# A change to a kernel

A Trainium2 kernel in raw Bass. Each change is traced through the code before it is run; then its result is given, and at the end why.

## The inputs

From the reference program:

~~~python
D_MODEL = 1024
BATCH = 1
SEQ = 512
DEPTH = 1
CTX_LEN = 256
GRID_W = 64
HEAD_DIM = 128
N_Q_HEADS = D_MODEL // HEAD_DIM
N_KV_HEADS = N_Q_HEADS // 4
GQA_GROUP = N_Q_HEADS // N_KV_HEADS
ROPE_AXIS_DIM = HEAD_DIM // 2
ROPE_THETA = 10000.0
Q_BLOCK = 128
CONV_DIM = D_MODEL
CONV_WIDTH = 31
PEER_HEADS = 8
PEER_N_KEYS = 128
PEER_EXPERTS = PEER_N_KEYS * PEER_N_KEYS
PEER_TOPK = 16
PEER_KEY_DIM = 256
PEER_HALF = PEER_KEY_DIM // 2
PEER_CHUNK = 128
N_MOD = 6
EPS = 1e-6
Q_W = N_Q_HEADS * HEAD_DIM
KV_W = N_KV_HEADS * HEAD_DIM
IN_SPLITS = (Q_W, Q_W + KV_W, Q_W + 2 * KV_W, Q_W + 2 * KV_W + 2 * CONV_DIM, Q_W + 2 * KV_W + 2 * CONV_DIM + D_MODEL)
IN_W = IN_SPLITS[-1] + D_MODEL
HEAD_DIM_2 = 64
MOBA_HEADS = D_MODEL // 128
MOBA_WIDTH = MOBA_HEADS * HEAD_DIM_2
DIFF_HEADS = D_MODEL // 256
DIFF_QK_WIDTH = DIFF_HEADS * 2 * HEAD_DIM_2
DIFF_VDIM = 2 * HEAD_DIM_2
DIFF_WIDTH = DIFF_HEADS * DIFF_VDIM
MIX_WIDTH = MOBA_WIDTH + DIFF_WIDTH
MOBA_BLOCK = 256
def setup_inputs(seed=0):
    out = dict(first_inputs(seed))
    for name, value in second_inputs(seed + 1).items():
        if name != "x":
            out[name + "_2"] = value
    return out
def setup_inputs(seed=0):
    import zlib
    import numpy as np
    out = dict(_drawn_inputs(seed))
    spreads = {}
    factors = {'ctx': 4.842,
     'b_mod': 3.986,
     'norm1_g': 3.053,
     'q_norm_g': 8.0,
     'k_norm_g': 8.0,
     'conv_b': 8.0,
     'conv_ln_g': 2.921,
     'conv_ln_b': 8.0,
     'norm_g_2': 4.241,
     'moba_q_norm_2': 8.0,
     'moba_k_norm_2': 8.0,
     'diff_q_norm_2': 7.897,
     'diff_k_norm_2': 8.0,
     'lambda_q1_2': 4.359,
     'lambda_k1_2': 3.419,
     'lambda_q2_2': 3.068,
     'lambda_k2_2': 8.0,
     'diff_subln_2': 24.776}
    for name, (base, spread) in spreads.items():
        noise = np.random.default_rng([zlib.crc32(name.encode()), seed]).standard_normal(out[name].shape)
        drawn = base * np.exp(spread * noise) if base else spread * noise
        out[name] = __import__('jax').numpy.asarray(drawn.astype(out[name].dtype))
    for name, factor in factors.items():
        out[name] = (out[name] * factor).astype(out[name].dtype)
    return out
~~~

## The kernel

This version passes the check below. Parts that the changes do not touch are left out, as marked.

~~~python
from collections import namedtuple
from contextlib import ExitStack
import numpy as np
import concourse.bass as bass
from concourse import mybir
F32 = mybir.dt.float32
F32R = mybir.dt.float32r
U32 = mybir.dt.uint32
ALU = mybir.AluOpType
ACT = mybir.ActivationFunctionType
AX = mybir.AxisListType.X
T = 512
# ... lines 13 to 16 left out
NRAW = 4
NRING = 5
MROW = 512
NG = 32
NPARK = 16
NT = 384
NGB = 7
NOH = 11
# ... lines 25 to 42 left out
def attention_jobs():
    jobs = [None] * 32
    for cb, n in zip(range(2, 8), (5, 10, 14, 19, 23, 28)):
        jobs[n], jobs[n + 1] = ("w_u", 8 + cb), ("w_u", cb)
    for m, n in zip(range(5, 16), (0, 2, 3, 8, 12, 13, 17, 18, 22, 26, 27)):
        jobs[n] = ("w_g", m)
    return jobs
EARLY = [("w_u", 8), ("w_u", 0), ("w_u", 9), ("w_u", 1)] + [("w_g", m) for m in range(5)]
def stream_plan():
    def mv(w, g):
# ... lines 53 to 61 stand in the diff
        for w, g in (("u", NPARK + m), ("v", m), ("v", NPARK + m)):
            p += [(w, 4 * g + j) for j in range(4)]
    for g in (0, 1, 2, 4, 5, 6, 3, 7):
        p += mv("w_in2", g)
    return p + mv("w_out2", 0) + mv("w_out2", 1)
PLAN = stream_plan()
CH = {key: n for n, key in enumerate(PLAN)}
RING = {}
for _n, _key in enumerate(PLAN):
    if _key[0] != "w_mod":
        RING[_n] = len(RING)
BY_RING = list(RING)
V_ORDER = [g for m in range(NPARK) for g in (m, NPARK + m)]
GATHERED = [0]
for _m in range(NPARK):
    for _n in range(12):
        _k = 2 if 4 <= _n < 8 else 1
        if _m == NPARK // 2 and _n < 4:
            _k = (0, 1, 1, 2)[_n]
        GATHERED.append(GATHERED[-1] + _k)
# ... lines 82 to 92 left out
def second_order():
    out = []
    kinds = [("m", n) for n in range(16)] + [("d", n) for n in range(16)]
    for n in range(36):
        if n >= 4:
            out.append((kinds[n - 4][0] + "C", kinds[n - 4][1]))
        if 3 <= n < 35:
            out.append((kinds[n - 3][0] + "B", kinds[n - 3][1], 0))
        if n < 32:
            out.append((kinds[n][0] + "A", kinds[n][1]))
        out += FILL.get(n, [])
        if 3 <= n < 19:
            out.append(("mB", n - 3, 1))
        if n in (32, 33, 34):
            out.append(("dD", n - 32))
    return out + [("dD", 3), ("dD", 4)]
SECOND = second_order()
def psum_plan():
    uses, n_full, n_free = {}, [0] * 8, [0] * 8
    def use(tag, b, reads=1, fulls=1):
        need = n_free[b]
        n_full[b] += fulls
        n_free[b] += reads
        uses[tag] = Use(b, n_full[b], need, n_free[b])
# ... lines 117 to 125 left out
    for n, key in enumerate(EARLY):
# ... lines 127 to 135 left out
    for n, job in enumerate(attention_jobs()):
        use(("t", n, 0), 4)
        use(("t", n, 1), 5)
        if n + 2 < 32:
            for i in range(2):
                use(("s", n + 2, i), 2 * (n % 2) + i)
        if job:
            use(("j", n), 6)
        if n >= 1 and (n - 1) % 2 == 1:
            use(("y", n - 1), 7, 2)
    use(("y", 31), 7, 2)
    use(("mu",), 4)
# ... lines 148 to 156 stand in the diff
    for k in range(8):
        use(("h2", k), k % 4)
    for i in range(2):
        use(("xt", i), 6 + i)
        use(("g2", i), 4 + i)
    for m in range(16):
        use(("pq", m), m % 4)
    for j in range(4 * NPARK):
        use(("pk", j), 4 + j % 2)
# ... lines 166 to 173 left out
    for g in range(NPARK, NG):
# ... lines 175 to 195 left out
        elif what in ("mA", "dA"):
# ... lines 197 to 199 left out
        elif what in ("mB", "dB"):
            use(("tp", what[0], n, step[2]), 2)
        elif what in ("mC", "dC"):
# ... lines 203 to 214 left out
def ring_plan():
    out, n_chunk = {}, 0
    def inner(n):
        nonlocal n_chunk
        n_chunk += 1
        out[n] = ("chunk", n_chunk)
    def last(key, tag):
        out[CH[key]] = (f"full{USES[tag].bank}", USES[tag].full)
    for n, key in enumerate(PLAN):
        w, i = key[0], key[1]
        if w == "w_mod":
# ... lines 226 to 233 left out
        elif w == "u":
            last(key, ("pk", i) if i < 4 * NPARK else ("du", i // 4, i % 4))
# ... lines 236 to 240 left out
        elif w in ("w_ao", "w_co", "w_o"):
            last(key, (w[2:] if w != "w_o" else "wo", i))
        elif w == "w_pq":
            last(key, ("pq", i))
        elif key in EARLY:
            last(key, ("e", EARLY.index(key)))
    for n, job in enumerate(attention_jobs()):
        if job:
            last(job, ("j", n))
    return out
USED = ring_plan()
# ... lines 252 to 258 stand in the diff
    _w = "lov" if _c in LOW_DVE else "lo"
    _n[_w] += 1
    LOW[_c] = (_w, _n[_w])
ROOTS = {name: n + 1 for n, name in enumerate(
    ["x", "ctx", "qn0", "qn1", "qn2", "kn", "qn3", "conv", "h20", "h21", "h22", "h23", "r1", "r2",
     "n0", "n1", "n2", "n3", "sub2", "sub3"])}
LOW_V = [1, 3, 5, 6, 7]
LOW_G = [0, 2, 4]
SIGNALS = (
    "vecs", "ident", "iota", "rows", "cos", "sin", "ctx", "x", "crow", "crow1", "modw0", "modw1", "modw2", "modw3", "modw4", "modw5", "modw6", "modw7",
    "raw0", "raw1", "raw2", "raw3", "pkg0", "pkg1", "pkg2", "sga", "sgc", "x1", "keys", "pk0", "pk1", "pk2",
    "wd0", "wd1", "early_g0", "early_w0", "early_w1",
    "ga0", "ga1", "ga2", "ga3", "ga4", "ga5", "ga6", "wg0", "wg1", "gt0", "fin_g", "mrow", "out",
    "hi", "lo", "lov", "chunk", "wmod",
    "var", "std",
    "dve", "ones", "cs", "xs", "neg", "pinv", "m1b", "m1c", "kn", "qn", "conv", "sub", "cn", "mg", "mRl", "cRv",
    "hcv", "hxv", "h2v", "h3v", "h2s", "top", "weigh", "oh", "prod", "prodl", "h3s", "yb", "xn",
    "neg2", "diag", "eid", "sp", "x2", "pmix", "mixd", "gated", "expin", "lamin",
# ... lines 277 to 283 stand in the diff
    with ctx:
        s = {n: ctx.enter_context(nc.semaphore("s_" + n)) for n in SIGNALS}
        for i in range(8):
            s[f"full{i}"] = ctx.enter_context(nc.semaphore(f"s_full{i}"))
        full = [s[f"full{i}"] for i in range(8)]
        free = [ctx.enter_context(nc.semaphore(f"s_free{i}")) for i in range(8)]
        bank = [ctx.enter_context(nc.psum_tensor(f"bank{i}", [128, 512], F32)) for i in range(8)]
        def at(name, kb, shape, dt=F32):
# ... lines 292 to 300 left out
        raw = at("raw", 8, [128, NRAW, 1024])
        Rh = at("Rh", 24, [128, NRING, 1024], F32R)
        Rl = at("Rl", 44, [128, NRING, 1024], F32R)
        XAh, XAl = at("XAh", 72, [128, 8, 512], F32R), at("XAl", 88, [128, 8, 512], F32R)
        XBh, XBl = at("XBh", 104, [128, 8, 512], F32R), at("XBl", 120, [128, 8, 512], F32R)
        XA, XB = (XAh, XAl), (XBh, XBl)
# ... lines 307 to 310 left out
        modw = [at(f"modw{i}", o, [128, 1024]) for i, o in enumerate(
# ... lines 312 to 329 left out
        pkg = [at(f"pkg{i}", FB + o, [128, 512]) for i, o in enumerate((58, 60, 34))]
        P1 = [at(f"P1_{i}", FB + o, [128, 768]) for i, o in enumerate((28, 31, 64))]
# ... lines 332 to 334 left out
        lt = [at(f"lt{i}", FB + 2 + 2 * i, [128, 512]) for i in range(4)]
# ... lines 336 to 361 left out
        pk = [at(f"pk{i}", FB + o, [128, NT]) for i, o in enumerate((34, 42, 68))]
# ... lines 363 to 367 left out
        ohA = at("ohA", FB + 60, [128, NOH, 128])
        ohB = at("ohB", FB + 65.5, [128, NOH, 128])
        ga = [at(f"ga{i}", o, [128, 1024])
              for i, o in enumerate((FB + 60, FB + 64, FB + 32, FB + 36, FB + 40, 128, 132))]
# ... lines 372 to 378 left out
        sq2 = [at(f"sq2_{i}", o, [128, 256]) for i, o in enumerate((FB + 70.5, 135))]
# ... lines 380 to 382 left out
        Pb = [at(f"Pb{i}", o, [128, 512]) for i, o in enumerate((FB + 62, FB + 64, FB + 66, FB + 68, 64, 66, 68, 70))]
# ... lines 384 to 411 left out
        JOB = {n: CH[job] for n, job in enumerate(jobs) if job}
        GATES = [("e", 4 + m) for m in range(5)] + [("j", n) for n, job in enumerate(jobs) if job and job[0] == "w_g"]
        GATE_OF = {n: int(job[1]) for n, job in enumerate(jobs) if job and job[0] == "w_g"}
# ... lines 415 to 417 left out
        for cb in range(8):
            for part, key in enumerate((("w_u", 8 + cb), ("w_u", cb))):
                GLU[cb, part] = ("e", EARLY.index(key)) if cb < 2 else ("j", jobs.index(key))
        def sync_program(e):
            made = 0
            def loads(upto):
                nonlocal made
                while made <= min(upto, len(PLAN) - 1):
                    n = made
                    if n >= NRAW:
                        if n - NRAW in MODS:
                            e.wait_ge(s["wmod"], MODS[n - NRAW])
                        else:
                            low, count = LOW[n - NRAW]
                            e.wait_ge(s[low], count)
                    e.dma_start(raw[:, n % NRAW, :], key_ap(PLAN[n])).then_inc(s[f"raw{n % NRAW}"], 16)
                    made += 1
# ... lines 435 to 444 left out
            for k in range(8):
                for i in range(2):
                    if k == 7 and i == 1:
                        e.wait_ge(s["ssq"], 4)
                    e.dma_start(modw[2 * k + i][:, :], a["w_mod"][8 * i + k]).then_inc(s[f"modw{k}"], 16)
                if k == 0:
                    e.dma_start(vecs[:, :], a["vecs"]).then_inc(s["vecs"], 16)
                if k in (1, 4):
                    loads(k // 4 * 2 + 1)
                if k == 3:
                    e.dma_start(cs[:, :, :], a["ctx"].rearrange("(b p) d -> p b d", p=128)).then_inc(s["ctx"], 16)
            e.wait_ge(s["ssq"], 6)
            e.dma_start(crow[:, 1, :], a["crow"][1].partition_broadcast(128)).then_inc(s["crow1"], 16)
            for n, key in enumerate(EARLY):
                loads(CH[key] + 4)
                if key[0] == "w_g":
                    store_gate(key[1])
            for n in range(32):
                if n in JOB:
# ... lines 464 to 470 stand in the diff
            e.dma_start(sga[:, :, :], gg[0:8].rearrange("m p t -> p m t")).then_inc(s["sga"], 16)
            loads(CH["w_ao", 7] + 1)
            e.dma_start(sgc[:, :, :], gg[8:16].rearrange("m p t -> p m t")).then_inc(s["sgc"], 16)
            loads(CH["w_o", 2])
# ... lines 475 to 482 stand in the diff
                loads(CH["u", j] + 4)
                store_parked(j)
            def load_weights(p, lo, hi, name):
                g = V_ORDER[p]
                e.dma_start(wg[p % 2][:, lo:hi, :], wd[lo:hi, :, 4 * g:4 * g + 4, :].rearrange("q i j t -> i q (j t)")
                            ).then_inc(s[name], 16)
            def load_parked(p, name):
                g = V_ORDER[p]
                e.dma_start(gt[0][:, :, :], gd[4 * g:4 * g + 4].rearrange("j p t -> p j t")).then_inc(s[name], 16)
            for q in range(12):
                loads(CH["u", 52 + q] + 4)
# ... lines 494 to 509 left out
            for m in range(NPARK):
                for j in range(4):
                    loads(CH["u", 4 * (NPARK + m) + j] + 4)
                for p in (2 * m + 2, 2 * m + 3):
                    if p < NG:
                        e.wait_ge(s["prod"], 4 * (p - 1))
                        load_weights(p, 0, 12, f"wg{p % 2}")
                        if p % 2 == 0:
                            if m == 0:
                                for sm, count in pk_stores(4 * NPARK):
# ... lines 520 to 522 left out
                    for j in range(4):
                        loads(CH["v", 4 * V_ORDER[p - 2] + j] + 4)
            loads(CH["v", 4 * NG - 1] + 4)
# ... lines 526 to 528 left out
            e.wait_ge(s["h3g"], 3)
            e.dma_start(mrow[:, :], a["mrow"]).then_inc(s["mrow"], 16)
            loads(len(PLAN) - 1)
# ... lines 532 to 538 left out
            for sm, count in pk_stores(4 * NPARK):
# ... lines 540 to 544 left out
        def tensor_program(e):
            def hold(tag):
                u = USES[tag]
                if u.need:
                    e.wait_ge(free[u.bank], u.need)
                return bank[u.bank], full[u.bank]
            def chunk(key):
                n = CH[key]
                low, count = LOW[n]
                e.wait_ge(s[low], count)
                r = RING[n] % NRING
                return Rh[:, r, :], Rl[:, r, :]
            def mm3(o, sh, sl, mh, ml, first, last):
                e.matmul(o, sh, mh, start=first, stop=False)
                e.matmul(o, sh, ml, start=False, stop=False)
                return e.matmul(o, sl, mh, start=False, stop=last)
# ... lines 561 to 565 left out
            def gemm_T(key, X, tag, ready=None, t0=0):
                hi, lo = chunk(key)
                o, done = hold(tag)
                for k in range(8):
                    if ready:
                        ready(k)
                    c = slice(k * 128, k * 128 + 128)
                    t = mm3(o[:, 0:T - t0], hi[:, c], lo[:, c], X[0][:, k, t0:T], X[1][:, k, t0:T], k == 0, k == 7)
                t.then_inc(done, 1)
            def gemm_tok_chunk(key, q, work, X_of, ready=None):
                hi, lo = chunk(key)
                for n, tag in enumerate(work):
                    X, tb = X_of[n]
                    if q == 0:
                        o, done = hold(tag)
                    else:
                        o, done = bank[USES[tag].bank], full[USES[tag].bank]
                    for kk in range(2):
# ... lines 584 to 586 left out
                        c = slice(kk * 512, kk * 512 + 512)
                        tok = slice(tb * 128, tb * 128 + 128)
                        t = mm3(o[:, :], X[0][:, k, tok], X[1][:, k, tok], hi[:, c], lo[:, c], k == 0, k == 7)
                    if q == 3:
                        t.then_inc(done, 1)
                    elif n == len(work) - 1:
                        t.then_inc(s["chunk"], 1)
            def turned(name, src, nb, ready):
                for k in range(8):
                    o, done = hold((name, k))
# ... lines 597 to 607 left out
            for g in range(2):
                for q in range(4):
                    gemm_tok_chunk(("w_qkv", g, q), q, [("q", g, tb) for tb in range(4)], [(XA, tb) for tb in range(4)],
                                   (lambda n, k: blocks("hx", k) if n == 0 else None) if g == 0 else None)
            turned("hc", cs, 2, cs_ready)
            for q in range(4):
                gemm_tok_chunk(("w_qkv", 2, q), q, [("v", n) for n in range(6)],
                               [(XA, tb) for tb in range(4)] + [(XB, tb) for tb in range(2)],
                               lambda n, k: blocks("hc", k) if n == 4 else None)
            for n, key in enumerate(EARLY):
                gemm_T(key, XA, ("e", n))
            for h in range(2):
                for i, n0, nn in ((0, 0, 4), (1, 4, 2)):
                    o, done = hold(("kT", h, i))
# ... lines 622 to 627 left out
            for h in range(8):
                o, done = hold(("qT", h))
# ... lines 630 to 634 left out
            def scores1(n):
# ... lines 636 to 639 left out
                for i, c0, w in ((0, 0, 512), (1, 512, 256)):
                    o, done = hold(("s", n, i))
                    e.matmul(o[:, 0:w], qT[:, h, qb * 128:(qb + 1) * 128], kT[:, h // 4, c0:c0 + w],
                             start=True, stop=True).then_inc(done, 1)
            def turn1(n):
                for i, k0, nk in ((0, 0, 4), (1, 4, 2)):
                    o, done = hold(("t", n, i))
# ... lines 647 to 652 left out
            def values1(n):
                h, half = n // 4, (n % 4) // 2
                o, done = hold(("y", n))
# ... lines 656 to 663 left out
            for n, job in enumerate(jobs):
# ... lines 665 to 667 left out
                if job:
                    gemm_T(job, XA, ("j", n))
# ... lines 670 to 672 left out
            def merge_att(cb):
                if cb == 0:
                    e.wait_ge(free[7], USES["y", 31].done)
                gemm_T(("w_ao", cb), XB, ("ao", cb))
            for cb in range(6):
                merge_att(cb)
            o, done = hold(("mu",))
            e.wait_ge(s["ones"], 1)
            for cb in range(8):
                e.wait_ge(s["conv"], cb + 1)
                t = e.matmul(o[:, :], ones[:, :], cout[:, cb, :], start=(cb == 0), stop=(cb == 7))
            t.then_inc(done, 1)
            merge_att(6)
            o, _ = hold(("var",))
            for cb in range(8):
                e.wait_ge(s["sqc"], cb + 1)
# ... lines 689 to 700 stand in the diff
                gemm_T(("w_o", cb), XB, ("wo", cb), merged_ready if cb == 0 else None)
            def add_T(name, y_, ready):
                for tb in range(4):
                    for i in range(2):
                        o, done = hold((name, tb, i))
                        if tb == 0 and i == 0:
                            ready()
                        for k in range(4):
                            t = e.transpose(o[:, k * 128:(k + 1) * 128], y_(4 * i + k, slice(tb * 128, (tb + 1) * 128)),
                                            ident[:, :])
                        t.then_inc(done, 1)
            def y1_ready():
                e.wait_ge(free[3], USES["wo", 7].done)
# ... lines 714 to 716 left out
            def turned_back(k):
                u = USES["h2", k]
                y = USES["xt", k // 4]
                if k % 4 == 0:
                    hold(("xt", k // 4))
# ... lines 722 to 727 left out
            for k in range(8):
                o, done = hold(("h2", k))
# ... lines 730 to 738 left out
            for m in range(16):
                gemm_T(("w_pq", m), XA, ("pq", m), (lambda k: blocks("h2", k)) if m == 0 else None)
                if m == 10:
                    e.wait_ge(s["diag"], 1)
                    for i in range(2):
                        o, done = hold(("g2", i))
# ... lines 745 to 748 left out
            def parked(j):
                hi, lo = chunk(("u", j))
                o, done = hold(("pk", j))
                for k in range(8):
                    c = slice(k * 128, k * 128 + 128)
                    t = mm3(o[:, 0:NT], hi[:, c], lo[:, c], XAh[:, k, 128:T], XAl[:, k, 128:T], k == 0, k == 7)
# ... lines 755 to 762 left out
            def scores2(tb):
# ... lines 764 to 766 left out
                for q in range(4):
                    o, done = hold(("sc", tb, q))
# ... lines 769 to 773 left out
            def by_pair(tb):
                o, done = hold(("bp", tb))
# ... lines 776 to 788 left out
            for q in range(12):
                steps = parked(52 + q)
                for t4 in range(8):
                    o, done = hold(("oh", q, t4))
                    for r in range(4):
                        tok = 32 * q + 4 * t4 + r
                        slot = tok % NOH
                        if r % 2:
                            e.wait_ge(s["ohA"], tok // 2 + 1)
                        e.wait_ge(s["oh"], tok + 1)
                        t = e.matmul(o[:, r * 128:(r + 1) * 128], ohA[:, slot, :], ohB[:, slot, :], start=True, stop=True)
                    t.then_inc(done, 1)
                    next(steps)
            def second(p, j):
                hi, lo = chunk(("v", 4 * V_ORDER[p] + j))
# ... lines 804 to 806 left out
                for tb in range(3):
                    o = [bank[2 * tb], bank[2 * tb + 1]]
                    if first:
                        for i in range(2):
                            hold(("y2", tb, i))
                    tok = slice(tb * 128, tb * 128 + 128)
                    for i in range(2):
                        e.matmul(o[i][:, :], XGh[:, x, tok], hi[:, 512 * i:512 * i + 512], start=first, stop=False)
                    for i in range(2):
                        e.matmul(o[i][:, :], XGh[:, x, tok], lo[:, 512 * i:512 * i + 512], start=False, stop=False)
                    for i in range(2):
                        t = e.matmul(o[i][:, :], XGl[:, x, tok], hi[:, 512 * i:512 * i + 512], start=False, stop=last)
                        if last:
                            t.then_inc(full[2 * tb + i], 1)
                if not last:
                    t.then_inc(s["chunk"], 1)
            for m in range(NPARK):
                for j in range(4):
                    gemm_T(("u", 4 * (NPARK + m) + j), XA, ("du", NPARK + m, j), t0=128)
# ... lines 826 to 831 left out
            def project(g, q):
                gemm_tok_chunk(("w_in2", g, q), q, [("pj", g, tb) for tb in range(4)], [(XA, tb) for tb in range(4)],
                               (lambda n, k: blocks("h3", k) if n == 0 else None) if g == 0 else None)
            def turn2(kind, blk):
                o, done = hold(("tu", kind, blk))
# ... lines 837 to 853 left out
            def turned_mixed(k):
                o, done = hold(("tm", k))
# ... lines 856 to 863 left out
            def out_chunk(g, q):
                gemm_tok_chunk(("w_out2", g, q), q, [("out", g, tb) for tb in range(4)],
                               [(XA, tb) for tb in range(4)], mixed_ready if g == 0 else None)
            n_ss = 0
            for step in SECOND:
# ... lines 869 to 875 left out
                elif what in ("mA", "dA"):
# ... lines 877 to 879 left out
                    for half in range(2):
                        o, done = hold(("ss", n_ss))
# ... lines 882 to 890 left out
                elif what in ("mB", "dB"):
# ... lines 892 to 894 left out
                    o, done = hold(("tp", what[0], n, half))
# ... lines 896 to 902 left out
                elif what == "mC":
                    j, qb = n // 4, n % 4
                    o, done = hold(("ap", "m", n))
# ... lines 906 to 915 left out
                elif what == "dC":
                    h, qb = n // 4, n % 4
                    o, done = hold(("ap", "d", n))
# ... lines 919 to 936 left out
        def scalar_program(e):
            split = 0
            def ahead(last):
                nonlocal split
                while split <= min(last, len(PLAN) - 1):
                    n = split
                    split += 1
                    if n in MODS:
                        continue
                    r = RING[n]
                    e.wait_ge(s[f"raw{n % NRAW}"], 16 * (n // NRAW + 1))
                    if r >= NRING:
                        read, count = USED[BY_RING[r - NRING]]
                        e.wait_ge(s[read], count)
                    e.activation(Rh[:, r % NRING, :], raw[:, n % NRAW, :], ACT.Copy).then_inc(s["hi"], 1)
# ... lines 952 to 954 left out
            def high(name, X, off, n, tmp, chunks=None):
                for k in range(8):
                    if chunks and k - 1 in chunks:
                        ahead(chunks[k - 1])
# ... lines 959 to 980 left out
            high("hx", XA, 0, 512, tmps1, {0: 1, 5: 3})
            e.wait_ge(s["crow1"], 16)
            e.activation(crow[:, 1, :], crow[:, 1, :], ACT.Silu).then_inc(s["sc"], 1)
            def queries(g):
                ahead(CH["w_qkv", g, 3] + 3)
# ... lines 986 to 1002 left out
            ahead(CH["w_qkv", 2, 0])
# ... lines 1004 to 1006 left out
            for q in range(4):
                ahead(CH["w_qkv", 2, q] + 3)
                if q in (1, 3):
                    queries_norm((q + 1) // 2)
            for n in range(6):
                u = USES["v", n]
                e.wait_ge(full[u.bank], u.full)
                if n == 5:
                    e.wait_ge(s["hcg"], 3)
# ... lines 1016 to 1034 left out
            for n, key in enumerate(EARLY):
                ahead(CH[key] + 3)
# ... lines 1037 to 1092 left out
            for n, job in enumerate(jobs):
# ... lines 1094 to 1098 left out
                if job:
                    ahead(JOB[n] + 3)
# ... lines 1101 to 1105 left out
                    values1(n - 1)
            values1(31)
            ahead(CH["w_ao", 2])
            e.wait_ge(s["sga"], 16)
            for m in range(8):
                e.activation(sga[:, m, :], sga[:, m, :], ACT.Sigmoid).then_inc(s["sgas"], 1)
            ahead(CH["w_ao", 7])
            for cb in range(8):
                e.wait_ge(s["sub"], cb + 1)
# ... lines 1115 to 1141 stand in the diff
            for b in range(4):
                u = USES["x1", b, 1]
                e.wait_ge(free[u.bank], u.done)
                if b:
                    e.wait_ge(s["sqd"], b)
                e.activation(jk2[:, :], x1[:, b, :], ACT.Square, accum_out=sml[:, 128 + 2 * b:129 + 2 * b]
                             ).then_inc(s["sqd"], 1)
                root(f"h2{b}", sml[:, 129 + 2 * b:130 + 2 * b])
            high("h2", XA, 0, 512, lu)
# ... lines 1151 to 1156 left out
            for m in range(16):
                ahead(CH["w_pq", m] + 4)
# ... lines 1159 to 1169 left out
            def park(j0, n):
                for j in range(j0, j0 + n):
                    ahead(CH["u", j] + 3)
# ... lines 1173 to 1199 left out
            for q in range(12):
                w = wb[q % 2]
                for t4 in range(8):
# ... lines 1203 to 1208 left out
                    if t4 == 0:
                        ahead(CH["u", 52 + q] + 3)
# ... lines 1211 to 1224 left out
            for m in range(NPARK):
                for j in range(4):
                    g = NPARK + m
                    ahead(CH["u", 4 * g + j] + 3)
                    if m == NPARK // 2 and j == 0:
# ... lines 1230 to 1238 left out
                for j in range(4):
                    ahead(CH["v", 4 * m + j] + 3)
# ... lines 1241 to 1245 left out
                for j in range(4):
                    ahead(CH["v", 4 * (NPARK + m) + j] + 3)
                    if m < NPARK - 1:
                        weighed(2 * m + 2, j)
            for b in range(4):
                e.wait_ge(s["x2"], b + 1)
                for i, v in enumerate((x1, yb)):
# ... lines 1253 to 1260 left out
            high("h3", XA, 0, 512, lu)
            def project(g, q):
                ahead(CH["w_in2", g, q] + 3)
# ... lines 1264 to 1291 left out
            def mixed_high(k):
# ... lines 1293 to 1297 left out
                e.activation(XAh[:, k, :], bank[u.bank][:, :], ACT.Copy).then_inc(s["tmh"], 1)
            n_ss = 0
            for step in SECOND:
# ... lines 1301 to 1360 left out
                elif what == "out":
                    ahead(CH["w_out2", 0, n] + 3)
            for k in range(4, 8):
                mixed_high(k)
            ahead(len(PLAN) - 1)
        def gpsimd_program(e):
            made = 0
            def lows(last):
                nonlocal made
                while made <= min(last, len(PLAN) - 1):
                    n = made
                    made += 1
                    if n in MODS or n in LOW_DVE:
                        continue
                    r = RING[n]
                    e.wait_ge(s["hi"], r + 1)
                    e.tensor_tensor(Rl[:, r % NRING, :], raw[:, n % NRAW, :], Rh[:, r % NRING, :].bitcast(F32),
                                    ALU.subtract).then_inc(s["lo"], 1)
            def low(name, X, off, n, tmp, chunks=None):
                for k in LOW_G:
                    if chunks and k - 1 in chunks:
                        lows(chunks[k - 1])
                    e.wait_ge(s[name + "h"], k + 1)
                    e.tensor_tensor(X[1][:, k, off:off + n], tmp[k % 4][:, 0:n], X[0][:, k, off:off + n].bitcast(F32),
                                    ALU.subtract).then_inc(s[name + "g"], 1)
            low("hx", XA, 0, 512, tmps1, {1: 1})
# ... lines 1387 to 1399 stand in the diff
            e.wait_ge(s["iota"], 16)
            e.wait_ge(free[6], USES["bp", 3].done)
            e.wait_ge(s["pk2"], 16 * len(range(2, 52, 3)))
            for tok in range(1, NT, 2):
                if tok >= NOH:
                    y = USES["oh", (tok - NOH) // 32, (tok - NOH) % 32 // 4]
                    e.wait_ge(full[y.bank], y.full)
                e.tensor_scalar(ohA[:, tok % NOH, :], iota[:, :], idx3[:, 0, tok:tok + 1], None, ALU.is_equal
                                ).then_inc(s["ohA"], 1)
# ... lines 1409 to 1425 left out
            e.wait_ge(s["ohA"], NT // 2)
            for sm, count in pk_stores(4 * NPARK):
# ... lines 1428 to 1433 left out
            lows(CH["v", 4 * NG - 1] + 2)
            low("h3", XA, 0, 512, lu)
            lows(len(PLAN) - 1)
        def vector_program(e):
# ... lines 1438 to 1454 left out
            def into_T(name, X, off, n, scl, sft, tmp, first=None):
                def low(k):
                    if k in LOW_V:
                        e.wait_ge(s[name + "h"], k + 1)
                        e.tensor_tensor(X[1][:, k, off:off + n], tmp[k % 4][:, 0:n],
                                        X[0][:, k, off:off + n].bitcast(F32), ALU.subtract).then_inc(s[name + "v"], 1)
# ... lines 1461 to 1516 left out
            into_T("hx", XA, 0, 512, a1, mod[:, 0:8, 0], tmps1, first_mods)
# ... lines 1518 to 1598 left out
            def modulation(m0, m1):
                for m in range(m0, m1):
                    n = CH["w_mod", m]
                    e.wait_ge(s[f"raw{n % NRAW}"], 16 * (n // NRAW + 1))
                    mod_row(raw[:, n % NRAW, :], 0, m).then_inc(s["wmod"], 1)
# ... lines 1604 to 1621 left out
                    ins = e.scalar_tensor_tensor(out=o, in0=g[:, j:j + 512], scalar=vec("taps", 31 * cb + j), in1=o,
                                                 op0=ALU.mult, op1=ALU.add)
                    if j < 30:
                        t = own(ins)
                    else:
                        ins.then_inc(s["conv"], 1)
                yield
            def all_taps():
                for cb in range(8):
# ... lines 1631 to 1636 stand in the diff
                    n_taps += 1
            def scores1(n):
                ks = sml[:, 104 + 8 * (n % 3):112 + 8 * (n % 3)]
                u0, u1 = USES["s", n, 0], USES["s", n, 1]
                e.wait_ge(full[u0.bank], u0.full)
                own(e.tensor_reduce(ks[:, 0:1], bank[u0.bank][:, :], AX, ALU.max))
                tap()
                e.wait_ge(full[u1.bank], u1.full)
                t = own(e.tensor_reduce(ks[:, 1:2], bank[u1.bank][:, 0:256], AX, ALU.max))
# ... lines 1646 to 1661 left out
            def values_low(n):
                u = USES["y", n]
                sl = (slice(None), n // 4, slice(((n % 4) // 2) * 256, ((n % 4) // 2) * 256 + 256))
                e.wait_ge(free[u.bank], u.done - 1)
                e.tensor_tensor(XBl[sl], bank[u.bank][:, 0:256], XBh[sl].bitcast(F32), ALU.subtract
# ... lines 1667 to 1686 left out
            def merge_att(cb):
                u = USES["ao", cb]
                e.wait_ge(full[u.bank], u.full)
                e.wait_ge(s["sgas"], cb + 1)
                e.tensor_tensor(sga[:, cb, :], sga[:, cb, :], bank[u.bank][:, :], ALU.mult).then_inc(free[u.bank], 1)
            for i in range(3):
                modulation(16 + 2 * i, 18 + 2 * i)
                while n_taps < 7 * 31 + (12, 22, 31)[i]:
                    tap()
                merge_att(i)
            u = USES["mu",]
            e.wait_ge(full[u.bank], u.full)
            e.tensor_scalar(mu[:, :], bank[u.bank][:, :], 1.0 / D, None, ALU.mult).then_inc(free[u.bank], 1)
            e.wait_ge(free[u.bank], u.done)
# ... lines 1701 to 1708 stand in the diff
            merge_att(5)
            e.wait_ge(s["std"], ROOTS["conv"])
# ... lines 1711 to 1726 stand in the diff
            for cb in range(8):
                u, y = USES["co", cb], USES["ao", cb]
                e.wait_ge(full[u.bank], u.full)
                e.wait_ge(s["sgcs"], cb + 1)
                e.tensor_tensor(sgc[:, cb, :], sgc[:, cb, :], bank[u.bank][:, :], ALU.mult).then_inc(free[u.bank], 1)
# ... lines 1732 to 1738 stand in the diff
            e.wait_ge(s["cRh"], 8)
            after(t_mod)
            for cb in range(8):
                u = USES["wo", cb]
                e.wait_ge(full[u.bank], u.full)
                e.tensor_scalar(cout[:, cb, :], bank[u.bank][:, :], mod[:, 16 + cb, 0:1], None, ALU.mult
                                ).then_inc(free[u.bank], 1)
                if cb < 6:
                    modulation(34 + cb, 35 + cb)
# ... lines 1748 to 1766 left out
            into_T("h2", XA, 0, 512, a2, mod[:, 24:32, 0], lu)
            modulation(40, 48)
# ... lines 1769 to 1778 left out
            def best16(a_, b_, last=None):
# ... lines 1780 to 1784 left out
                for i, r in enumerate(both):
                    after(t0[i])
                    t1.append(own(e.match_replace(r[1], r[2][:, 0:8], r[0], -3.0e38)))
# ... lines 1788 to 1790 left out
                for i, r in enumerate(both):
                    after(t1[i])
                    t3.append(own(e.max(r[2][:, 8:16], r[1])))
                for i, r in enumerate(both):
# ... lines 1795 to 1808 left out
            def topk_pairs(tb):
# ... lines 1810 to 1822 left out
                e.tensor_tensor(sel[:, 2, :].rearrange("p (h k) -> p h k", k=16), bv[:, :, :],
                                bv[:, :, 0:1].broadcast_to([128, 8, 16]), ALU.subtract).then_inc(s["expin"], 1)
                for j, (op, imm) in enumerate(((ALU.logical_shift_right, 4), (ALU.bitwise_and, 15))):
# ... lines 1826 to 1863 left out
            for q in range(12):
                for t4 in range(8):
                    if t4 == 5:
                        c = LATE[q]
                        r = RING[c]
                        e.wait_ge(s["hi"], r + 1)
                        e.tensor_tensor(Rl[:, r % NRING, :], raw[:, c % NRAW, :], Rh[:, r % NRING, :].bitcast(F32),
                                        ALU.subtract).then_inc(s["lov"], 1)
                    for r in range(4):
# ... lines 1873 to 1877 left out
                        if r % 2 == 0:
                            own(e.tensor_scalar(ohA[:, slot, :], iota[:, :], idx3[:, 0, tok:tok + 1], None, ALU.is_equal))
# ... lines 1880 to 1889 left out
                elif i == 0:
                    e.wait_ge(s["gt0"], 16 * (p // 2))
                else:
                    u = USES["du", V_ORDER[p], j]
                    e.wait_ge(free[u.bank], u.done)
                e.tensor_tensor(vq, vq, wg[i][:, :, 32 * j:32 * j + 32], ALU.mult).then_inc(s["prod"], 1)
            def product_low(p, j):
                i = p % 2
# ... lines 1898 to 1910 stand in the diff
                while taken < upto:
                    n = taken
                    taken += 1
                    v = ga[n % NGB][:, :]
                    if n == 0:
                        for i in range(2):
                            u = USES["xt", i]
                            e.wait_ge(free[u.bank], u.done)
# ... lines 1919 to 1926 left out
                    else:
                        e.wait_ge(s["sp"], n)
                        j = n - 128
                        if j == 0:
                            t = e.tensor_scalar(y0[:, :], v, act0[:, 0:1], None, ALU.mult)
                        else:
                            t = e.scalar_tensor_tensor(out=y0[:, :], in0=v, scalar=act0[:, j:j + 1], in1=y0[:, :],
                                                       op0=ALU.mult, op1=ALU.add)
# ... lines 1935 to 1941 stand in the diff
                        now = (2 * m + 1, n - 1)
                    else:
                        now = (2 * m + 2, n - 8) if n >= 8 and m < NPARK - 1 else None
                    if now:
                        product(*now)
                    gathered(GATHERED[12 * m + n] + 1)
                    if now:
                        product_low(*now)
# ... lines 1950 to 1962 left out
            for tb in range(3):
                for i in range(2):
                    u = USES["y2", tb, i]
                    h = slice(512 * i, 512 * i + 512)
# ... lines 1967 to 1991 left out
            into_T("h3", XA, 0, 512, vec("ng2", 0, 8), None, lu)
# ... lines 1993 to 2032 left out
            for n, (p, q) in enumerate((("lq1", "lk1"), ("lq2", "lk2"))):
# ... lines 2034 to 2038 left out
            t = own(e.tensor_tensor(lam[:, 4:5], lam[:, 3:4], lam[:, 2:3], ALU.subtract))
# ... lines 2040 to 2057 left out
            def mixed_low(k):
                u = USES["tm", k]
                e.wait_ge(s["tmh"], k + 1)
                e.tensor_tensor(XAl[:, k, :], bank[u.bank][:, :], XAh[:, k, :].bitcast(F32), ALU.subtract
# ... lines 2062 to 2172 left out
def kernel(**inp):
# ... lines 2174 to 2200 left out
    arr = {
# ... lines 2202 to 2208 left out
        "w_mod": f["w_mod"][0].T.reshape(48, 128, 1024),
# ... lines 2210 to 2212 left out
        "w_ao": stat(f["w_attn_o"][0]), "w_co": stat(f["w_conv_o"][0]), "w_o": stat(f["w_out"][0]),
        "w_pq": stat(f["peer_wq"][0]),
# ... lines 2215 to 2229 left out
    a["gd"] = nc.dram_tensor("gd", (4 * NPARK, 128, NT), F32).ap()
# ... lines 2231 to 2234 left out
~~~

## The check

Each version is built for the chip and then run in the instruction-level simulator with its race detector on. The run must end, and the outputs must be finite and agree with the reference within bounds. A version can fail by a data race, a semaphore race, a deadlock, NaN or inf, wrong values, a read of memory that it has not written, or a refusal by the build. The simulator fills memory that was never written with NaN and refuses most reads of bytes that still belong to an earlier tile.

## Change 1, to the kernel above

~~~diff
--- before.py
+++ after.py
@@ -53,9 +53,15 @@
         return [(w, g, q) for q in range(4)]
     p = mv("w_qkv", 0) + mv("w_qkv", 1) + mv("w_qkv", 2) + EARLY
     p += [job for job in attention_jobs() if job]
-    for i, w in enumerate(("w_ao", "w_co", "w_o", "w_pq")):
+    for m in range(8):
+        p += [("w_ao", m), ("w_mod", 16 + m)]
+    p += [("w_co", m) for m in range(4)]
+    for m, mods in zip(range(4, 8), ((24, 25), (26, 27), (28, 29), (30,))):
+        p += [("w_mod", n) for n in mods] + [("w_co", m)]
+    p.append(("w_mod", 31))
+    for i, w in enumerate(("w_o", "w_pq")):
         for m in range(8):
-            p += [(w, m), ("w_mod", 16 + 8 * i + m)]
+            p += [(w, m), ("w_mod", 32 + 8 * i + m)]
     p += [("w_pq", m) for m in range(8, 16)]
     p += [("u", j) for j in range(4 * NPARK)]
     for m in range(NPARK):
@@ -148,9 +154,10 @@
     use(("var",), 5, 1, 0)
     for cb in range(8):
         use(("ao", cb), (0, 1, 2, 3, 6, 7, 0, 1)[cb])
-    for w in ("co", "wo"):
-        for cb in range(8):
-            use((w, cb), cb % 4)
+    for cb in range(8):
+        use(("co", cb), (2, 3, 6, 7, 0, 1, 2, 3)[cb])
+    for cb in range(8):
+        use(("wo", cb), cb % 4)
     for tb in range(4):
         for i in range(2):
             use(("x1", tb, i), 4 + (2 * tb + i) % 4)
@@ -252,7 +259,7 @@
 MODS = {n: i + 1 for i, n in enumerate(n for n, key in enumerate(PLAN) if key[0] == "w_mod")}
 LATE = [CH["u", 52 + q] + 3 for q in range(12)]
 DENSE = CH["u", 4 * NPARK]
-LOW_DVE = set(LATE) | set(range(DENSE, DENSE + 12 * NPARK))
+LOW_DVE = {CH["w_co", m] for m in range(4)} | set(LATE) | set(range(DENSE, DENSE + 12 * NPARK))
 LOW = {}
 _n = {"lo": 0, "lov": 0}
 for _c in RING:
@@ -277,7 +284,7 @@
     "xtb",
     "actg", "pnorm", "sc", "ssq", "kst", "sq", "gb", "pexp", "sgas", "sgcs", "sqc", "cRh", "mRh", "hch", "hxh", "h2h", "h3h",
     "wexp", "prodh", "pexp2", "sil", "tmh", "lam", "ltv", "sqd",
-    "hcg", "hxg", "h2g", "h3g", "cRg", "ohA",
+    "hcg", "hxg", "h2g", "h3g", "ohA",
 )
 def build(nc, a, out):
     ctx = ExitStack()
@@ -464,7 +471,7 @@
                     loads(JOB[n] + 4)
                 if n in GATE_OF:
                     store_gate(GATE_OF[n])
-            loads(CH["w_ao", 1] + 1)
+            loads(CH["w_ao", 2])
             for i in range(3):
                 e.wait_ge(s[f"pkg{i}"], 16 * PKG.count(i))
             e.wait_ge(free[7], USES["y", 31].done)
@@ -475,8 +482,7 @@
             e.wait_ge(s["mRl"], 8)
             e.dma_start(x1[:, :, :], a["x"].rearrange("(b p) d -> p b d", p=128)).then_inc(s["x1"], 16)
             loads(CH["w_o", 7] + 4)
-            e.wait_ge(s["cRv"], 4)
-            e.wait_ge(s["cRg"], 4)
+            e.wait_ge(s["cRv"], 8)
             e.dma_start(keys[:, :, :], a["keys"]).then_inc(s["keys"], 16)
             loads(CH["w_pq", 15] + 4)
             for j in range(52):
@@ -689,12 +695,19 @@
                 e.matmul(o[:, :], ones[:, :], lt[cb % 4][:, :], start=(cb == 0), stop=(cb == 7)).then_inc(s["ltv"], 1)
             merge_att(7)
             def conv_ready(k):
-                if k % 2:
-                    e.wait_ge(s["cRv"], k // 2 + 1)
-                else:
-                    e.wait_ge(s["cRg"], k // 2 + 1)
-            for cb in range(8):
-                gemm_T(("w_co", cb), XA, ("co", cb), conv_ready if cb == 0 else None)
+                e.wait_ge(s["cRv"], k + 1)
+            held = [hold(("co", cb)) for cb in range(4)]
+            for k in range(8):
+                conv_ready(k)
+                for cb in range(4):
+                    o, done = held[cb]
+                    hi, lo = chunk(("w_co", cb))
+                    c = slice(k * 128, k * 128 + 128)
+                    t = mm3(o[:, :], hi[:, c], lo[:, c], XAh[:, k, :], XAl[:, k, :], k == 0, k == 7)
+                    if k == 7:
+                        t.then_inc(done, 1)
+            for cb in range(4, 8):
+                gemm_T(("w_co", cb), XA, ("co", cb))
             def merged_ready(k):
                 e.wait_ge(s["mRl"], k + 1)
             for cb in range(8):
@@ -1115,27 +1128,24 @@
                 if cb >= 4:
                     e.wait_ge(s["ltv"], cb - 3)
                 e.activation(lt[cb % 4][:, :], cout[:, cb, :], ACT.Square).then_inc(s["sqc"], 1)
+            ahead(CH["w_co", 1])
             root("conv", rsd[:, :])
+            ahead(CH["w_co", 3])
             for cb in range(8):
                 i = cb % 4
                 e.wait_ge(s["cn"], cb + 1)
                 if cb >= 4:
-                    if cb % 2:
-                        e.wait_ge(s["cRv"], (cb - 4) // 2 + 1)
-                    else:
-                        e.wait_ge(s["cRg"], (cb - 4) // 2 + 1)
+                    e.wait_ge(s["cRv"], cb - 3)
                 e.activation(lt[i][:, :], cout[:, cb, :], ACT.Silu, bias=vec("lnb", cb), scale=vec("lng", cb)
                              ).then_inc(s["sil"], 1)
                 e.wait_ge(s["sil"], cb + 1)
                 e.activation(XAh[:, cb, :], lt[i][:, :], ACT.Copy).then_inc(s["cRh"], 1)
-                if cb == 3:
-                    ahead(CH["w_co", 0])
-            ahead(CH["w_co", 1])
+            ahead(CH["w_co", 4])
             e.wait_ge(s["sgc"], 16)
             for m in range(8):
                 e.activation(sgc[:, m, :], sgc[:, m, :], ACT.Sigmoid).then_inc(s["sgcs"], 1)
             for cb in range(8):
-                ahead(CH["w_co", cb] + 4)
+                ahead(BY_RING[RING[CH["w_co", cb]] + NRING])
                 e.wait_ge(s["mg"], cb + 1)
                 e.activation(XBh[:, cb, :], sgc[:, cb, :], ACT.Copy).then_inc(s["mRh"], 1)
             ahead(CH["w_o", 7] + 4)
@@ -1387,13 +1397,6 @@
             lows(CH["w_qkv", 2, 0])
             low("hc", XB, 0, 256, tmps)
             lows(CH["w_ao", 7])
-            for cb in range(8):
-                if cb % 2 == 0:
-                    e.wait_ge(s["cRh"], cb + 1)
-                    e.tensor_tensor(XAl[:, cb, :], lt[cb % 4][:, :], XAh[:, cb, :].bitcast(F32), ALU.subtract
-                                    ).then_inc(s["cRg"], 1)
-                elif cb == 3:
-                    lows(CH["w_co", 0])
             lows(CH["w_o", 7] + 4)
             low("h2", XA, 0, 512, lu)
             lows(CH["u", 51] + 3)
@@ -1631,6 +1634,11 @@
                     yield from conv(cb)
             taps = all_taps()
             n_taps = 0
+            def low_half(c):
+                r = RING[c]
+                e.wait_ge(s["hi"], r + 1)
+                e.tensor_tensor(Rl[:, r % NRING, :], raw[:, c % NRAW, :], Rh[:, r % NRING, :].bitcast(F32),
+                                ALU.subtract).then_inc(s["lov"], 1)
             def tap():
                 nonlocal n_taps
                 if next(taps, True) is None:
@@ -1701,8 +1709,11 @@
             e.wait_ge(s["conv"], 8)
             for cb in range(8):
                 e.tensor_tensor(cout[:, cb, :], cout[:, cb, :], mu[:, :], ALU.subtract).then_inc(s["sub"], 1)
+            modulation(22, 24)
+            low_half(CH["w_co", 0])
             merge_att(3)
             merge_att(4)
+            low_half(CH["w_co", 1])
             u = USES["var",]
             e.wait_ge(s["ltv"], 8)
             variance("conv", rsd[:, :], bank[u.bank][:, :], D)
@@ -1711,16 +1722,25 @@
             e.reciprocal(rsd[:, :], rsd[:, :]).then_inc(free[u.bank], 1)
             e.wait_ge(free[u.bank], u.done)
             e.wait_ge(s["sub"], 8)
-            for cb in range(8):
+            def conv_normed(cb):
                 e.tensor_tensor(cout[:, cb, :], cout[:, cb, :], rsd[:, :], ALU.mult).then_inc(s["cn"], 1)
-                if cb % 2:
-                    e.wait_ge(s["cRh"], cb + 1)
-                    e.tensor_tensor(XAl[:, cb, :], lt[cb % 4][:, :], XAh[:, cb, :].bitcast(F32), ALU.subtract
-                                    ).then_inc(s["cRv"], 1)
-                    if cb == 1:
-                        modulation(22, 24)
-                    if cb in (3, 7):
-                        merge_att(6 + cb // 4)
+            def conv_low(cb):
+                e.wait_ge(s["cRh"], cb + 1)
+                e.tensor_tensor(XAl[:, cb, :], lt[cb % 4][:, :], XAh[:, cb, :].bitcast(F32), ALU.subtract
+                                ).then_inc(s["cRv"], 1)
+            conv_normed(0)
+            conv_normed(1)
+            low_half(CH["w_co", 2])
+            conv_normed(2)
+            conv_low(0)
+            low_half(CH["w_co", 3])
+            for cb in range(3, 8):
+                conv_normed(cb)
+                conv_low(cb - 2)
+            conv_low(6)
+            conv_low(7)
+            merge_att(6)
+            merge_att(7)
             modulation(24, 26)
             e.wait_ge(s["wmod"], 8)
             t_mod = mod_bias(16, 24, 0, n_own)
@@ -1732,7 +1752,7 @@
                 e.wait_ge(free[y.bank], y.done)
                 e.wait_ge(free[u.bank], u.done)
                 e.tensor_tensor(sgc[:, cb, :], sgc[:, cb, :], sga[:, cb, :], ALU.add).then_inc(s["mg"], 1)
-                modulation(26 + cb, 27 + cb)
+                modulation(*((26, 28), (28, 30), (30, 31), (31, 32), (32, 33), (33, 34), (34, 34), (34, 34))[cb])
                 e.wait_ge(s["mRh"], cb + 1)
                 e.tensor_tensor(XBl[:, cb, :], sgc[:, cb, :], XBh[:, cb, :].bitcast(F32), ALU.subtract
                                 ).then_inc(s["mRl"], 1)
@@ -1898,13 +1918,9 @@
                 e.wait_ge(s["prodh"], 4 * p + j + 1)
                 e.tensor_tensor(XGl[:, 4 * i + j, :], gt[i][:, j, :], XGh[:, 4 * i + j, :].bitcast(F32), ALU.subtract
                                 ).then_inc(s["prodl"], 1)
-            def low_half(n):
-                c = DENSE + n
-                r = RING[c]
-                if n < 12 * NPARK and c not in LATE:
-                    e.wait_ge(s["hi"], r + 1)
-                    e.tensor_tensor(Rl[:, r % NRING, :], raw[:, c % NRAW, :], Rh[:, r % NRING, :].bitcast(F32),
-                                    ALU.subtract).then_inc(s["lov"], 1)
+            def stage_low(n):
+                if n < 12 * NPARK and DENSE + n not in LATE:
+                    low_half(DENSE + n)
             taken = 0
             def gathered(upto):
                 nonlocal taken
@@ -1935,7 +1951,7 @@
                     t.then_inc(s["sp"], 1)
             for m in range(NPARK):
                 for n in range(12):
-                    low_half(12 * m + n + 2)
+                    stage_low(12 * m + n + 2)
                     if m == 0 and n < 8:
                         now = (1, n - 4) if n >= 4 else None
                     elif 1 <= n <= 4:
~~~

### Trace

1. The hunks, in order.
- PLAN: `w_ao` stays paired with mod16..23; then co0..3, mod24, 25, co4, mod26, 27, co5, mod28, 29, co6, mod30, co7, mod31; `w_o` and `w_pq` are paired from mod32.
- `psum_plan`: `co` moves to banks (2,3,6,7,0,1,2,3); `wo` keeps cb%4.
- `LOW_DVE`: gains co0..3, so their low halves count on `lov`.
- SIGNALS: `cRg` goes.
- Sync: `loads(CH["w_ao", 2])`, and the keys DMA waits `cRv` 8.
- Tensor: co0..3 interleaved over k in four held banks.
- Scalar: `ahead` calls moved; the merge loop uses `ahead(BY_RING[RING[CH["w_co", cb]] + NRING])`.
- GpSimd: its conv low block is removed.
- Vector: `low_half` is defined earlier, with `conv_normed`/`conv_low`; merges and `modulation` are rescheduled; `stage_low` wraps `low_half`.

2. Plan positions. Let P = CH[w_ao,0] and R its ring index. `ao_m` = P+2m, mod16+m = P+2m+1. Then co0..3 = P+16..19, mod24/25 = P+20/21, co4 = P+22, mod26/27 = P+23/24, co5 = P+25, mod28/29 = P+26/27, co6 = P+28, mod30 = P+29, co7 = P+30, mod31 = P+31, wo0 = P+32, mod32 = P+33, wo1 = P+34, mod33 = P+35, wo2 = P+36, wo3 = P+38, wo4 = P+40. Modulations stay numerically ordered, so the `wmod` counts match the vector order 16..47. Ring indices: ao = R..R+7, co = R+8..R+15, wo = R+16..R+23.

3. Banks. Does any `co` take a bank before its `ao` is drained? co0 on bank 2 follows ao2, co1 on 3 follows ao3, co2 on 6 follows ao4, co3 on 7 follows ao5, co4 on 0 follows ao6, co5 on 1 follows ao7. `use` records each need and `hold` waits it. Holding four at once needs vector merges 2..5, all of which precede the `std` wait. Each open accumulation has its own bank, so the start flag, which the Trainium skill's PSUM page says clears a whole 2 KiB bank in the quadrants written, cannot hit a neighbouring group. Closed.

4. Removed `cRg` and the GpSimd block. All eight XAl blocks are now written by `conv_low(cb)` after `cRh` >= cb+1. It reads `lt[cb % 4]`; scalar overwrites that for cb >= 4 after `cRv` >= cb-3, meaning the low of block cb-4 is done. `conv_ready(k)` waits `cRv` k+1, and the vector order of lows is 0,1,..,7. The keys DMA now waits all 8. These waits replace the removed pair.

5. Low halves of co0..3. `low_half(CH["w_co",0])` waits `hi` R+9. Scalar reaches `ahead(CH["w_co", 1])` after the squares. co0's ring slot needs ao3 full, co1's needs ao4 full, both issued by tensor before `mu`. Raw P+16 waits the low of ao6, and P+17 waits `wmod` for mod22, given by `modulation(22, 24)` immediately before the first `low_half`. co2 and co3 (P+18, P+19) need ao7's low and mod23; their hi needs ao5 and ao6 full, which tensor issues without waiting for vector's later work. Vector issues co0, co1, co2, co3 in plan order, so LOW's counts on `lov` match. Does `root("conv")` between them block? It needs the variance, which vector does after `low_half` of co1, already split by `ahead(co1)`. No cycle here.

6. Conv pipeline. Vector runs normed 0, 1, low_half(co2), normed 2, low 0, low_half(co3), then normed cb, low cb-2. Scalar block 4 needs `cn` 5 and `cRv` 1; `conv_low(0)` needs only `cRh` 1. For block 7, `cn` 8 precedes `conv_low(5)`, and scalar needs `cRv` 4, already given. It flows.

7. Sync's early load. `loads(CH["w_ao", 2])` = P+4 waits the low of ao0. Scalar's attention-loop `ahead(JOB[n] + 3)` at the last job (P-1) splits through P+2, and GpSimd `lows(CH["w_ao", 7])` follows. It does not depend on the `sga` DMA that sync issues later.

8. The merge loop, scalar side, run by hand. `RING[CH["w_co",cb]] + 5` = R+13+cb.
- cb=0: co5 (P+25). Its raw needs mod25, given by `modulation(24, 26)`; its ring slot needs co0 full.
- cb=1: co6 (P+28); raw needs mod27, done by vector at cb=0 ahead of its `mRh` wait.
- cb=2: co7 (P+30); raw needs mod28, done at cb=1.
- cb=3: wo0 (P+32); raw needs co6's low; ring needs co3 full.
- cb=4: wo1 (P+34); cb=5: wo2 (P+36), raw needing wo0's low.
- cb=6: R+19 = wo3, P+38.
- cb=7: wo4, P+40.

The question is whether sync has loaded P+38 when scalar is at cb=6.

9. Sync's order around that point. After the `sgc` DMA stands `loads(CH["w_o", 2])`, which stops at P+36. The next line is `e.wait_ge(s["mRl"], 8)`, then the x1 DMA, and only then `loads(CH["w_o", 7] + 4)`, the first call that covers P+38. The line numbering leaves nothing between these lines. `raw` is loaded only by this `loads`.

10. Who gives `mRl` 8? Vector's loop: for each cb, `e.wait_ge(s["mRh"], cb + 1)` and then the subtract with `.then_inc(s["mRl"], 1)`. `mRh` comes from scalar's `e.activation(XBh[:, cb, :], ...)`, placed after that iteration's `ahead`. At cb=6 scalar first runs `ahead(P+38)`, whose loop waits `e.wait_ge(s[f"raw{n % NRAW}"], 16 * (n // NRAW + 1))` for n = P+38. The previous DMA on that raw slot is P+34, so the semaphore stands 16 short. `mRh` stays at 6, vector waits for 7, `mRl` stays at 6, and sync waits for 8. This is a closed cycle: scalar on sync, sync on vector, vector on scalar.

11. Could the old expression have met it? `ahead(CH["w_co", 7] + 4)` in the old plan reached index P+34 = wo1, below sync's P+36. The new lookahead goes two weights past what sync has loaded. The cycle depends on no timing.

12. Remaining places. The `modulation` tuples in the merge loop cover 26..33, and (34, 34) is empty; `modulation(34 + cb, ...)` then continues at 34, so counts are complete. `stage_low` keeps the old bounds test. wo banks follow `co` releases through `use`. None of these changes step 10.

13. Weighing. No unordered access was found in the conv buffers, the banks or the ring slots. The fault is the wait at cb=6, met on every schedule: the kernel is expected to stop with scalar waiting for the raw load of wo3, sync on `mRl` 8 and vector on `mRh` 7. The forecast is a deadlock.

Verdict before the run: it deadlocks (chance of passing: 3 in 100).

### Result

The version deadlocked.

~~~text
DeadlockException: Deadlock detected!
simulate(): machine quiescent with 30 timeline(s) still parked — deadlock:
  core 0 I-11109: parked on SemWait { wait: SyncWait { sync_type: semaphore, id: 150, ant_name: Some("s_hi"), wait_mode: sem_ge_imm, wait_value: Some(64), wait_reg: None }, receive_overhead_ns: 35 }
  core 0 I-15150: parked on SemWait { wait: SyncWait { sync_type: semaphore, id: 171, ant_name: Some("s_mRl"), wait_mode: sem_ge_imm, wait_value: Some(7), wait_reg: None }, receive_overhead_ns: 29 }
[cut]
~~~

## Trying a fix

Steps 8 to 10 found it. With R = 44, `s_hi` 64 is the split of wo3, ring index 63. `s_mRl` 7 is `merged_ready(6)` on tensor; sync's wait for 8 is cut off. Sync must supply raw up to wo4 before that wait, which keeps the new lookahead.

~~~diff
--- before.py
+++ after.py
@@ -479,5 +479,5 @@
             loads(CH["w_ao", 7] + 1)
             e.dma_start(sgc[:, :, :], gg[8:16].rearrange("m p t -> p m t")).then_inc(s["sgc"], 16)
-            loads(CH["w_o", 2])
+            loads(CH["w_o", 4])
             e.wait_ge(s["mRl"], 8)
             e.dma_start(x1[:, :, :], a["x"].rearrange("(b p) d -> p b d", p=128)).then_inc(s["x1"], 16)
~~~

Scalar's loop reaches at most P+40, and sync now loads that far before waiting `mRl` 8. The added loads P+37 to P+40 need mod32, the low of wo1, mod33 and the low of wo2, all reachable by the iteration cb=5. The ring slots need co6 and co7 full, whose banks are freed at cb=0 and cb=1. Counts and space stay unchanged. The remaining risk is a race in the rescheduled conv or merge part that the deadlock hid. Chance of passing: 85 in 100.

The patched version passed the check.

The pass confirms that the early load of `w_o` 3 and 4 was what the three engines lacked; the patched version was not run on a chip. It cures the fault and keeps the look-ahead of `NRING`. The added loads put no new condition on the x1 DMA, since `mRl` 8 already needs both weights split. No printed line shows another place to mend. The pass does not prove each hunk of the change on its own.

## Why change 1 failed

The deciding rule comes from the code: engines that wait in a circle, each for an increment that follows another's wait, never move. Before the change, scalar's look-ahead in the merge loop ended at `w_o` 1, while sync had loaded through `w_o` 2 before it waited for `mRl`. The Trainium skill's page on debugging hangs lists unsatisfiable semaphore waits as a cause, so a chip would hang too (not run).

The trace in hindsight. The forecast of a deadlock was right, and steps 8 to 10 decided it; they hold. The pass of the patched version shows that the conv pipeline, the bank changes and the counts of steps 3 to 6 and 12 do not fail this check once the cycle is gone.

To carry over. When a change lengthens one engine's look-ahead inside a loop whose increments another engine awaits, compute its target for the last trips and compare it with how far the loading engine has gone before its next wait on that loop.
